# A change to a kernel

A Trainium2 kernel in raw Bass. Each change is traced through the code before it is run; then its result is given, and at the end why.

## The inputs

From the reference program:

~~~python
D_MODEL = 1024
BATCH = 1
SEQ = 512
DEPTH = 2
GRID_W = 64
CTX_LEN = 256
N_AB = (DEPTH + 1) // 2
N_C = DEPTH // 2
A_HEADS = 8
A_KV_HEADS = 2
A_HEAD_DIM = 64
A_WIDTH = A_HEADS * A_HEAD_DIM
A_KV_WIDTH = A_KV_HEADS * A_HEAD_DIM
WINDOW = 128
Q_BLOCK = WINDOW
ROPE_BASE = 10000.0
B_WIDTH = D_MODEL // 2
CONV_W = 3
AB_IN_WIDTH = 2 * A_WIDTH + 2 * A_KV_WIDTH + 4 * B_WIDTH
AB_OUT_WIDTH = A_WIDTH + B_WIDTH
C_HEADS = 8
C_KEY_DIM = 128
C_VAL_DIM = D_MODEL // C_HEADS
C_F_WIDTH = C_HEADS * C_KEY_DIM
C_I_WIDTH = C_HEADS * C_VAL_DIM
C_IN_WIDTH = 3 * C_F_WIDTH + 2 * C_I_WIDTH
CHUNK = 32
DEEPNORM_ALPHA = (2 * DEPTH) ** 0.25
DEEPNORM_BETA = (8 * DEPTH) ** -0.25
LN_EPS = 1e-5
RMS_EPS = 1e-6
N_EVEN = (DEPTH + 1) // 2
N_ODD = DEPTH // 2
HEAD_DIM = 64
ATT_HEADS = D_MODEL // (2 * HEAD_DIM)
ATT_WIDTH = ATT_HEADS * HEAD_DIM
ROPE_DIM = HEAD_DIM // 4
ROPE_THETA = 500000.0
DILATED_BRANCHES = ((128, 1), (512, 4), (2048, 16))
ATT_BLOCK = 128
NEG_INF = -1e30
def setup_inputs(seed=0):
    out = dict(first_inputs(seed))
    for name, value in second_inputs(seed + 1).items():
        if name != "x":
            out[name + "_2"] = value
    return out
def setup_inputs(seed=0):
    import zlib
    import numpy as np
    out = dict(_drawn_inputs(seed))
    spreads = {}
    factors = {'ctx': 3.771,
     'sink_ab': 64.0,
     'gnorm_c': 6.724,
     's5_a_re_2': 200.0,
     'rg_conv_b_2': 3.287,
     'rg_b_r_2': 62.602,
     'rg_b_i_2': 26.327,
     's5_a_im_2': 30.32,
     's5_log_dt_2': 36.08,
     's5_b_re_2': 42.248,
     's5_b_im_2': 40.176,
     's5_c_re_2': 41.632,
     's5_c_im_2': 40.872}
    for name, (base, spread) in spreads.items():
        noise = np.random.default_rng([zlib.crc32(name.encode()), seed]).standard_normal(out[name].shape)
        drawn = base * np.exp(spread * noise) if base else spread * noise
        out[name] = __import__('jax').numpy.asarray(drawn.astype(out[name].dtype))
    for name, factor in factors.items():
        out[name] = (out[name] * factor).astype(out[name].dtype)
    return out
~~~

## The kernel

This version passes the check below. Parts that the changes do not touch are left out, as marked.

~~~python
from contextlib import ExitStack
import numpy as np
import concourse.bass as bass
from concourse import mybir
F32 = mybir.dt.float32
U32 = mybir.dt.uint32
I32 = mybir.dt.int32
ALU = mybir.AluOpType
ACT = mybir.ActivationFunctionType
AX = mybir.AxisListType
P = 128
D = 1024
KD = D // P
L = 512
LC = 256
TL = L // P
# ... lines 17 to 27 left out
WC = 256
# ... lines 29 to 54 left out
    for qt in range(TL):
# ... lines 56 to 100 left out
def program(nc, a, out, stop=99):
    lay, tw = table_layout()
    ctx = ExitStack()
    with ctx:
        sems = {}
        def sem(name):
            if name not in sems:
                sems[name] = ctx.enter_context(nc.semaphore(name))
            return sems[name]
# ... lines 110 to 125 left out
        VEC = view(take_words(256), 256, name="vectors")
        MOD = view(take_words(96), 2, 24, 2, name="mods")
        SM = view(take_words(512), 512, name="small")
# ... lines 129 to 131 left out
        GT = view(gt_at, 2, D, name="gate_rows")
        x_at = take_words(6 * D)
        X = view(x_at, 6, D, name="resid")
# ... lines 135 to 144 left out
        emptied = {"v": sem("dve_emptied"), "a": sem("act_emptied")}
# ... lines 146 to 158 left out
        APB = view(w + 14608, 2, 640, name="a_probs")
        APT = view(w + 15888, 2, 640, name="a_probs_t")
# ... lines 161 to 301 left out
        def read_of(label):
            _, e, k = units[label]
            return emptied[e], k
# ... lines 305 to 310 left out
        def fill_of(label):
            return filled, units[label][0] + 1
        def bank(label):
            return ring[units[label][0] % 3]
# ... lines 315 to 325 left out
        block = ctx.enter_context(nc.Block())
        V_C, V_CC, V_BADA, V_CONV, V_NPRE, V_NFFN = 0, 8, 16, 64, 76, 92
        V_D, V_RCW, V_RCB, V_BR, V_BI, V_LAM = 128, 132, 164, 172, 180, 188
# ... lines 329 to 340 left out
        def cols(wap, c0, n=WC, k0=0, kt=KD):
            return [(0, n, wap[k0 * P:(k0 + kt) * P, c0:c0 + n].rearrange("(k p) n -> p k n", p=P))]
# ... lines 343 to 360 stand in the diff
                b = [(L, TL, None), (L + P, TL + 1, None)]
                if qt < TL:
                    if qt > 0:
                        b.append(((qt - 1) * P, qt - 1, tab("win_lo")))
                    b.append((qt * P, qt, None))
                    if qt < TL - 1:
                        b.append(((qt + 1) * P, qt + 1, tab("win_hi")))
# ... lines 368 to 370 left out
        def att_events(n, fill=()):
            for j in range(0, n + 2, 2):
# ... lines 373 to 381 left out
                for i in (j, j + 1) if j < n else ():
                    if i == j and i in fill:
                        yield "fill", i
# ... lines 385 to 387 left out
                    if i > j and i in fill:
                        yield "fill", i
        HEAD = {"A": (0, 4, 1, 5, 2, 6, 3, 7), "E": tuple(range(HEADS))}
        NT_ATT = {"A": TL + TC, "E": TL}
# ... lines 392 to 397 stand in the diff
            c, l = [TL, TL + 1], list(range(TL))
            return c + l if d == 0 else c[::-1] + l[::-1]
# ... lines 400 to 402 left out
        def _(pe):
            def take(label, engine):
# ... lines 405 to 410 left out
                order.append(label)
                return ring[n % 3]
            def chunk(pieces, kt=KD):
                n = len(chunks)
                s = n % WSLOTS
                chunks.append((pieces, kt))
# ... lines 417 to 419 left out
            def used_with_unit():
                released.append((filled, len(order)))
            def used_now(last):
                last.then_inc(wused, 1)
                released.append((wused, 1 + sum(x is wused for x, _ in released)))
            def gemm_f(name, wt, c0, n, ctx_on, eng, lat_on=True, pieces=None, lhs=None, rhs=HT):
# ... lines 426 to 435 left out
                if ctx_on:
                    ps = take(name + ".ctx", eng)
# ... lines 438 to 555 left out
            def turn_tiles(name, src, tiles, eng, at=None):
                for t in tiles:
                    ps = take(f"{name}{t}", eng)
                    for k in range(KD):
                        x = at(t, k) if at else src[:, t, k * P:(k + 1) * P]
                        last = pe.transpose(ps[:, k * P:(k + 1) * P], x, IDENT)
                    last.then_inc(filled, 1)
            def mod_rows(l, j):
                mod_no[l, j] = len(chunks)
# ... lines 565 to 571 left out
            def mod_turn(l, j):
                pe.wait_ge(*read_of(f"mr{l}.{j}"))
                ps = take(f"mod{l}.{j}", "a")
                for m in range(2):
                    last = pe.matmul(ps[:, 2 * m:2 * m + 2], MR[:, j % 2, m * P:(m + 1) * P], PICK, start=True, stop=True)
                last.then_inc(filled, 1)
            def mod_run(l, j0, j1):
                for j in range(j0, j1):
                    mod_rows(l, j)
                    if j > j0:
                        mod_turn(l, j - 1)
                mod_turn(l, j1 - 1)
            def gate_rows(l, n):
                for j in range(n):
                    pe.wait_ge(sem(f"gate_diag{l}"), j + 1)
                    ps = take(f"gate{l}.{j}", "a")
                    for h in range(2):
                        last = pe.matmul(ps[:, h * 512:(h + 1) * 512], ONES, DG[:, 4 * h:4 * h + 4, :],
                                         start=True, stop=True)
                    last.then_inc(filled, 1)
            def attention(kind, q_of, k_of, v_of, PB, PT, fill=None):
                n = NT_ATT[kind] * HEADS
                for what, i in att_events(n, FILLS[kind]):
# ... lines 595 to 601 stand in the diff
                        for b, (c0, _, mask) in enumerate(blocks):
                            for ps, hd in both:
                                last = pe.matmul(ps[:, b * P:(b + 1) * P], q_of(hd, qt), k_of(hd, c0), start=True, stop=True)
                                if b == len(blocks) - 1:
                                    last.then_inc(filled, 1)
                    elif what == "scores":
                        pass
                    elif what == "turn":
                        pe.wait_ge(sem(f"{kind}_scaled"), i + 1)
                        ps = take(f"{kind}t{i}", "v" if i % 2 else "a")
                        for b in range(len(att_blocks(kind, qt))):
                            last = pe.transpose(ps[:, b * P:(b + 1) * P], PB[:, i % 2, b * P:(b + 1) * P], IDENT)
                        last.then_inc(filled, 1)
                    elif what == "values" and i % 2 == 0:
                        pe.wait_ge(*read_of(f"{kind}t{i}"))
                        pe.wait_ge(*read_of(f"{kind}t{i + 1}"))
                        if kind == "E" and h % 4 == 0:
                            pe.wait_ge(*read_of(f"ev{h // 4}.{qt}"))
                        if place == 0 and qt >= 2:
                            pe.wait_ge(sem(f"{kind}_normed"), qt - 1)
                        blocks = att_blocks(kind, qt)
                        o = obank[qt % 2][:, place // 2 * P:(place // 2 + 1) * P]
                        for b, (_, vt, _) in enumerate(blocks):
                            for x in range(2):
                                last = pe.matmul(o[x * DH:(x + 1) * DH, :], v_of(HEAD[kind][place + x], vt), PT[:, x, b * P:(b + 1) * P],
                                                 start=b == 0, stop=b == len(blocks) - 1)
                                if b == len(blocks) - 1:
                                    last.then_inc(sem(f"{kind}_values"), 1)
# ... lines 630 to 634 left out
            pe.wait_ge(sem("x_in"), 32)
            turn_tiles("h0.", X, range(6), "a")
            pe.wait_ge(sem("silu_c"), 1)
            mod_run(0, 0, 8)
# ... lines 639 to 650 left out
            mod_run(0, 8, 12)
            split_f("ga0", head_columns(768, 0), "a", True, H_HI, H_LO)
            gate_rows(0, 2)
            pe.wait_ge(sem("tables_in"), 32)
            pe.wait_ge(*read_of("kv.ctx"))
            for c, tl in enumerate(([(AQ, 0), (AQ, 1)], [(AQ, 2), (AQ, 3)], [(AKV, 0)])):
                ps = take(f"rope{c}", "v")
                for j, (src, i) in enumerate(tl):
# ... lines 659 to 672 left out
            def y_product(o, t, hi, lo):
                ts = slice(t * P, (t + 1) * P)
                for k in range(KD):
                    pe.matmul(o, Y_HI[:, k, ts], hi[:, k, :], start=k == 0, stop=False)
                    pe.matmul(o, Y_HI[:, k, ts], lo[:, k, :], start=False, stop=False)
                    last = pe.matmul(o, Y_LO[:, k, ts], hi[:, k, :], start=False, stop=k == KD - 1)
# ... lines 679 to 686 stand in the diff
                    pe.wait_ge(sem("y_lo"), t + 1)
                y_product(ps[:, 0:WC], t, *parts_of["y", c]).then_inc(filled, 1)
                if t == TL - 1:
                    used_with_unit()
            def between(unit):
                if unit[0] == "mod":
# ... lines 693 to 698 stand in the diff
                    return
                nm, c, x, m = unit
                if x == 0 and m == 0:
                    parts_of[nm, c] = split_chunk(f"{nm}{c}", cols(wab, dict(AB_BETWEEN)[nm] + c * WC))
                hi, lo = parts_of[nm, c]
                t0, n = ((0, L), (L, LC))[x]
                ps = take(f"{nm}{c}.{x}{m}", "v")
                ms = slice(m * P, (m + 1) * P)
# ... lines 707 to 713 left out
            attention("A", lambda h, qt: AQ[64 * (h // 4):64 * (h // 4) + 64, h % 4, qt * P:(qt + 1) * P],
                      lambda h, c0: AKV[64 * (h // 4):64 * (h // 4) + 64, 0, c0:c0 + P],
                      lambda h, vt: AVT[:, vt, 64 * (h // 4):64 * (h // 4) + 64], APB, APT, between)
            for unit in Y_AFTER:
                y_unit(*unit[1:])
            for c in range(4):
                hi, lo = split_chunk(f"yc0.{c}", head_rows(c))
                ps = take(f"yc0.{c}", "v")
                for t in (4, 5):
                    if c == 0:
                        pe.wait_ge(sem("y_lo"), t + 1)
# ... lines 725 to 739 stand in the diff
            C_PARTS = {"z": 3, "q": 2, "i": 3, "g": 2}
            c_weights = {}
            def product(unit):
                kind, key, part = unit
                if part == 0:
                    c_weights[kind, key] = chunk(cols(wc, C_COLS[kind](key)))
                wv = c_weights[kind, key]
                n = products[unit] = len(products)
                if n >= 2:
                    pe.wait_ge(sem("products_emptied"), n - 1)
                ps = obank[n % 2]
                if kind in "zq" and part < 2:
                    for k in range(KD):
                        last = pe.matmul(ps[:, 0:L], wv[:, k, part * P:(part + 1) * P], HT[:, k, 0:L],
                                         start=k == 0, stop=k == KD - 1)
                elif kind == "z":
                    for m in range(HH):
                        for k in range(KD):
                            last = pe.matmul(ps[:, m * LC:(m + 1) * LC], wv[:, k, m * P:(m + 1) * P], HT[:, k, L:LT],
                                             start=k == 0, stop=k == KD - 1)
                else:
                    for j in range(2):
                        t = 2 * part + j
                        for k in range(KD):
                            last = pe.matmul(ps[:, j * WC:(j + 1) * WC], HT[:, k, t * P:(t + 1) * P], wv[:, k, :],
                                             start=k == 0, stop=k == KD - 1)
                last.then_inc(sem("products_filled"), 1)
                if part == C_PARTS[kind] - 1:
                    released.append((sem("products_filled"), n + 1))
# ... lines 769 to 793 left out
            def turn_heads(hb, ps):
                pe.wait_ge(sem("c_y"), hb + 1)
                for j in range(HH):
                    for t in range(TL):
# ... lines 798 to 804 stand in the diff
                b, q = st % 2, hb % 2
                Q_, I_ = HQ[q], HI[q]
                seq = hg_seq(d)
                slots = c_slots(st)
                def between(i):
                    if slots[i]:
                        product(slots[i])
                pe.wait_ge(sem("hg_ks"), st + 1)
                for part, chs in enumerate((seq[0:4], seq[4:5])):
                    ps = take(f"kt{st}.{part}", "a")
                    for j, ch in enumerate(chs):
# ... lines 816 to 824 left out
                for part, chs in enumerate((seq[0:4], seq[4:5])):
                    pe.wait_ge(*read_of(f"kt{st}.{part}"))
                    ps = take(f"su{st}.{part}", "v")
                    for j, ch in enumerate(chs):
                        for h in range(HH):
                            o = (HH * j + h) * P
                            last = pe.matmul(ps[:, o:o + P], HKT[part][:, HH * j + h, :], I_[:, ch, h * P:(h + 1) * P],
# ... lines 832 to 1070 left out
            for nm, wt in (("r", a["rg_w_r_2"][0]), ("i", a["rg_w_i_2"][0])):
                wv = chunk([(0, WC, wt.rearrange("h (k p) j -> p (h k) j", p=P))])
                for h in range(4):
                    pe.wait_ge(sem("rg_conv"), 2 * h + 2)
                    ps = take(f"rg{nm}{h}", "a")
# ... lines 1076 to 1088 left out
        def _(sp):
            sp.dma_start(TAB[:, 0:TAB_FIRST], a["tables"][:, 0:TAB_FIRST]).then_inc(sem("tables_in"), 16)
            for c0, rows, n in ROWS:
                r = c0 % P
                sp.dma_start(VR[r:r + n, c0 // P, :], rows).then_inc(sem("rows_in"), 16)
            sp.dma_start(X[:, 0:TL, :], a["x"][0].rearrange("(t p) n -> p t n", p=P)).then_inc(sem("x_in"), 16)
            sp.dma_start(X[:, TL:6, :], a["ctx"][0].rearrange("(t p) n -> p t n", p=P)).then_inc(sem("x_in"), 16)
            for n, (pieces, kt) in enumerate(chunks):
                if n == 10:
                    sp.dma_start(TAB[:, TAB_FIRST:tw], a["tables"][:, TAB_FIRST:tw]).then_inc(sem("tables_in"), 16)
                if n >= WSLOTS:
                    sp.wait_ge(*released[n - WSLOTS])
                if n == mod_no[1, 3]:
                    sp.wait_ge(*fill_of("cg1.11"))
                    sp.dma_start(X[:, 0:TL, :], a["x"][0].rearrange("(t p) n -> p t n", p=P)).then_inc(sem("x_in"), 16)
                    sp.dma_start(X[:, TL:6, :], a["ctx"][0].rearrange("(t p) n -> p t n", p=P)).then_inc(sem("x_in"), 16)
                for c0, m, src in pieces:
                    slot = WR[:, n % WSLOTS]
                    if c0 == "rows":
                        p0, p1, k0, k1 = m
                        sp.dma_start(slot[p0:p1, k0:k1, :], src).then_inc(wload[n % WSLOTS], 16)
                        continue
                    sp.dma_start(wide(slot)[:, 0:m, :] if c0 is None else slot[:, 0:kt, c0:c0 + m], src).then_inc(wload[n % WSLOTS], 16)
        @block.scalar
        def _(act):
            ch_ = Chain(act, "act_chain")
            link = ch_.link
            def pair(label, dst, c, ctx_, func=ACT.Copy):
# ... lines 1117 to 1120 left out
            def hi_upto(name):
                while made["a"] <= split_no[name]:
                    i = made["a"]
                    made["a"] += 1
                    slot, kt, w_hi, loaded, count_, by, done, _ = splits[i]
                    if by == "v":
                        continue
                    act.wait_ge(loaded, count_)
                    if i >= 2 and i != split_no["em1.0"]:
                        act.wait_ge(*released[split_chunks[i - 2]])
                    act.activation(w_hi[:, 0:kt, :], WR[:, slot, 0:kt, :], ACT.Copy).then_inc(done, 1)
# ... lines 1132 to 1137 left out
            for j, c0 in enumerate((V_C, V_CC)):
# ... lines 1139 to 1141 left out
            for t in range(6):
                act.wait_ge(*fill_of(f"h0.{t}"))
                act.activation(HT[:, :, t * P:(t + 1) * P], bank(f"h0.{t}")[:, :].rearrange("p (k c) -> p k c", k=KD),
                               ACT.Copy).then_inc(emptied["a"], 1)
            def mod_row_copy(l, j):
                act.wait_ge(*fill_of(f"mr{l}.{j}"))
                if j >= 2:
                    act.wait_ge(*fill_of(f"mod{l}.{j - 2}"))
                act.activation(MR[:, j % 2, :], bank(f"mr{l}.{j}")[:, 0:WC], ACT.Copy).then_inc(emptied["a"], 1)
            def mod_columns(l, j):
                act.wait_ge(*fill_of(f"mod{l}.{j}"))
                for m in range(2):
                    g = 24 * l + 2 * j + m
                    ins = act.activation(MOD[:, l, 2 * j + m, :], bank(f"mod{l}.{j}")[:, 2 * m:2 * m + 2], ACT.Identity,
                                         bias=VEC[:, V_BADA + g:V_BADA + g + 1])
                ins.then_inc(emptied["a"], 1)
            def mod_run(l, j0, j1):
                for j in range(j0, j1):
                    mod_row_copy(l, j)
                    if j > j0:
                        mod_columns(l, j - 1)
                mod_columns(l, j1 - 1)
            def gate_tables():
                for j in range(2):
                    act.wait_ge(*fill_of(f"gate0.{j}"))
                    ps = bank(f"gate0.{j}")
                    act.activation(GT[:, j, :], ps[:, :], ACT.Copy).then_inc(emptied["a"], 1)
            act.wait_ge(sem("bada_ready"), 1)
            mod_run(0, 0, 8)
            hi_upto("q0")
            act.wait_ge(*fill_of("h0.5"))
            for i in range(2 * KD):
                t0, t1 = ((0, L), (L, LT))[i // KD]
                act.wait_ge(sem("h0_made"), i + 1)
                act.activation(H_HI[:, i % KD, t0:t1], HT[:, i % KD, t0:t1], ACT.Copy).then_inc(sem("h_hi"), 1)
            hi_upto("q1")
            for c in range(2):
                for x in (0, 1):
                    pair(f"q{c}" + (".lat", ".ctx")[x], AQ, c, x)
                if c == 0:
                    hi_upto("kv")
            for x in (0, 1):
                pair("kv" + (".lat", ".ctx")[x], AKV, 0, x)
            mod_run(0, 8, 12)
            hi_upto("ga0")
            hi_upto("ga1")
            for x in (0, 1):
                pair("ga0" + (".lat", ".ctx")[x], AGA, 0, x, ACT.Silu)
            gate_tables()
            hi_upto("gb0")
            for x in (0, 1):
                pair("ga1" + (".lat", ".ctx")[x], AGA, 1, x, ACT.Silu)
            hi_upto("gb1")
            for x in (0, 1):
                pair("gb0" + (".lat", ".ctx")[x], AGB, 0, x, ACT.Silu)
            act.wait_ge(*fill_of("vtok"))
            act.activation(AVT[:, :, :], ring[units["vtok"][0] % 3][:, 0:6 * P].rearrange("p (t c) -> p t c", t=6), ACT.Copy).then_inc(emptied["a"], 1)
            hi_upto("bg0")
            for x in (0, 1):
                pair("gb1" + (".lat", ".ctx")[x], AGB, 1, x, ACT.Silu)
            def attention(kind, PB, PT, scale, sink, between, fill=None):
                n = NT_ATT[kind] * HEADS
                for what, i in att_events(n, FILLS[kind]):
# ... lines 1205 to 1211 stand in the diff
                        act.wait_ge(*fill_of(f"{kind}s{i}"))
                        ps = bank(f"{kind}s{i}")
                        act.wait_ge(sem(f"{kind}_max"), i + 1)
                        if i >= 2:
                            act.wait_ge(*fill_of(f"{kind}t{i - 2}"))
                        col = 32 + 16 * (qt % 2) + place
                        ins = act.activation(PB[:, i % 2, 0:nb * P], ps[:, 0:nb * P], ACT.Exp,
                                             bias=SM[:, col:col + 1], scale=scale,
                                             accum_out=SM[:, col + 8:col + 9])
                        ins.then_inc(emptied["a"], 1)
                        if i % 2 and sink:
                            act.wait_ge(sem(f"{kind}_sinkarg"), i // 2 + 1)
                            s0 = 64 + 8 * (qt % 2) + place - 1
                            act.activation(SM[:, s0:s0 + 2], SM[:, s0:s0 + 2], ACT.Exp).then_inc(sem(f"{kind}_sink"), 1)
                    elif what == "turn" and i % 2 == 0:
                        nb = len(att_blocks(kind, qt))
                        act.wait_ge(*fill_of(f"{kind}t{i}"))
                        ps = bank(f"{kind}t{i}")
                        if i >= 2:
                            act.wait_ge(sem(f"{kind}_values"), i - 1)
# ... lines 1232 to 1238 stand in the diff
            def woven(unit):
                if unit[0] == "mod":
# ... lines 1241 to 1280 stand in the diff
                ps = product_bank(unit)
                two = ps[:, :].rearrange("p (t c) -> p t c", t=2)
                if kind == "z" and part < 2:
                    ins = act.activation(HZ[k % 2][:, part, 0:L], ps[:, 0:L], ACT.Copy)
                elif kind == "z":
                    ins = act.activation(HZ[k % 2][:, :, L:LT], two, ACT.Copy)
                elif kind == "q":
                    ins = act.activation(HQ[k % 2][:, part, :], ps[:, 0:L], ACT.Silu)
                elif kind == "i":
                    ins = act.activation(HI[k % 2][:, 2 * part:2 * part + 2, :], two, ACT.Copy)
                else:
                    if unit == G_UNITS[0]:
                        act.wait_ge(sem("hg_w"), 7 * (LAST - 1))
                    ins = act.activation(CG[k][:, 2 * part:2 * part + 2, :], two, ACT.Silu)
                ins.then_inc(sem("products_emptied"), 1)
# ... lines 1296 to 1309 left out
            def state_factors(st):
# ... lines 1311 to 1316 left out
                for h in range(HH):
                    for c in range(TL if d else TL + TC):
                        cs = slice(c * P, (c + 1) * P)
                        last = act.activation((HT_ if d else HZ)[b][:, h, cs], HP[b][:, h, cs], ACT.Exp, scale=-1.0, bias=PL[b][:, h, c:c + 1])
# ... lines 1321 to 1336 left out
                    act.dma_start(SROW[48:64, 32 * s:32 * s + 32], a["s5_d_2"][0].rearrange("(j g) c -> j (g c)", g=2)).then_inc(sem("s5_rows_in"), 16)
            def heads_hi(hb):
# ... lines 1339 to 1346 stand in the diff
                take_product(("q", 0, part))
            take_product(("i", 0, 0))
# ... lines 1349 to 1351 left out
            take_product(("i", 0, 1))
            take_product(("i", 0, 2))
            for st, (hb, d) in enumerate(STEPS):
                more = st + 1 < len(STEPS)
                slots = c_slots(st)
                def between(i):
                    if slots[i]:
                        take_product(slots[i])
                if st:
                    act.wait_ge(*fill_of(f"su{st - 1}.1"))
                for part, n in enumerate((4 * HH, HH)):
                    act.wait_ge(*fill_of(f"kt{st}.{part}"))
                    act.activation(HKT[part][:, :, :], bank(f"kt{st}.{part}")[:, 0:n * P].rearrange("p (h c) -> p h c", h=n),
                                   ACT.Copy).then_inc(emptied["a"], 1)
# ... lines 1366 to 1398 left out
            for k, nm in enumerate(("re", "im")):
                act.dma_start(SCRAW[k], a[f"s5_c_{nm}_2"][0].rearrange("(i g) c p -> (g c) i p", i=4)).then_inc(sem("s5_c_in"), 16)
                act.dma_start(SBRAW[k], a[f"s5_b_{nm}_2"][0].rearrange("(j g) p c -> (g p) j c", g=2)).then_inc(sem("s5_b_in"), 16)
# ... lines 1402 to 1422 left out
            def square_x(n, t, junk):
                act.wait_ge(sem(f"x{n + 1}_ready"), t + 1)
                act.activation(junk[:, t % junk.shape[1], :], X[:, t, :], ACT.Square, scale=INV_SQRT_D, accum_out=X_SUM(t)).then_inc(sem("x_squares"), 1)
# ... lines 1426 to 1443 left out
            def s5_weights(k):
                act.wait_ge(*fill_of(f"sw{k}1"))
                act.activation(SWT[k][:, 8:16, :], bank(f"sw{k}1")[:, :].rearrange("p (j c) -> p j c", j=8),
                               ACT.Copy).then_inc(emptied["a"], 1)
# ... lines 1448 to 1452 left out
            for c in range(2):
                act.wait_ge(*fill_of(f"eu{c}"))
                act.activation(U_TOK[:, 8 * c:8 * c + 8, :, :].rearrange("p j s c -> p s j c"),
                               bank(f"eu{c}")[:, :].rearrange("p (s j c) -> p s j c", s=CH, j=8), ACT.Copy).then_inc(emptied["a"], 1)
            for k in range(2):
                s5_weights(k)
            for k in range(2):
                act.activation(SBR4[k][:, :, :, :], SBB[k].unsqueeze(2).to_broadcast([P, PAIRS, CH, SC_]),
                               ACT.Copy).then_inc(sem("s5_rep"), 1)
# ... lines 1462 to 1469 left out
            def e_woven(unit):
                if unit[0] == "ev":
                    _, c, t = unit
                    act.wait_ge(*fill_of(f"ev{c}.{t}"))
                    act.activation(EV[:, t, c * WC:(c + 1) * WC], bank(f"ev{c}.{t}")[:, 0:WC], ACT.Copy).then_inc(emptied["a"], 1)
# ... lines 1475 to 1484 left out
            def y_hi_e(t):
# ... lines 1486 to 1489 left out
                act.activation(E_HI[:, :, ts], EY[:, :, ts], ACT.Copy).then_inc(sem("ey_hi"), 1)
# ... lines 1491 to 1507 left out
            def x_hi_parts(index):
                for t in range(TL):
                    ts = slice(t * P, (t + 1) * P)
                    act.wait_ge(*read_of(f"n{index + 2}.{t}"))
                    act.activation(X_HI[:, :, ts], NT[:, :, ts], ACT.Copy).then_inc(sem("x_hi"), 1)
            def ffn(l, n):
                x_hi_parts(2 * l)
                for step, (what, half, c) in enumerate(ffn_steps()):
                    if what == "pair":
# ... lines 1517 to 1523 left out
                        act.activation(F_HI[c - HALVES[half][0]][:, :, :], FSG[:, q % 2], ACT.Copy).then_inc(sem("f_hi"), 1)
                    else:
                        if half == 0:
                            for g in range(2):
                                act.wait_ge(*fill_of(f"fm{l}0{c}.{g}"))
                                act.activation(FX[:, 2 * g:2 * g + 2, c * 512:(c + 1) * 512],
                                               bank(f"fm{l}0{c}.{g}")[:, :].rearrange("p (t c) -> p t c", t=2), ACT.Copy).then_inc(emptied["a"], 1)
# ... lines 1531 to 1546 left out
            def gate(nm, h, dst, func, scale, bias):
                act.wait_ge(*fill_of(f"rg{nm}{h}"))
# ... lines 1549 to 1571 left out
            def out_hi(t):
                act.wait_ge(sem("rg_out"), t + 1)
                act.activation(R_HI[:, t, :], RM[:, t, :], ACT.Copy).then_inc(sem("rg_out_hi"), 1)
# ... lines 1575 to 1593 left out
        def _(dve):
# ... lines 1595 to 1603 left out
            def modulated(l, name, tiles):
                for t in tiles:
                    dve.wait_ge(*fill_of(f"{name}{t}"))
                    ps = bank(f"{name}{t}")
                    j = 0 if t < TL else 1
                    for k in range(KD):
                        ins = dve.tensor_scalar(HT[:, k, t * P:(t + 1) * P], ps[:, k * P:(k + 1) * P], MOD[:, l, 8 + k, j:j + 1],
                                                MOD[:, l, k, j:j + 1], ALU.mult, ALU.add)
                    ins.then_inc(emptied["v"], 1)
# ... lines 1613 to 1620 left out
            def layer_norm(k, name, t0, t1, bc_count, between=None):
# ... lines 1622 to 1629 left out
                dve.wait_ge(sem("ln_root"), k)
# ... lines 1631 to 1684 left out
            def conv_part(i, x):
                s0, n, d0 = ((0, L, 0), (L + 2, LC, L))[x]
                acc = ACV[:, i % 2, d0:d0 + n]
                wcol = lambda j: VEC[:, V_CONV + 4 * j + i:V_CONV + 4 * j + i + 1]
                link(dve.tensor_scalar(acc, AU[:, i, s0:s0 + n], wcol(0), None, ALU.mult))
                for j in (1, 2):
                    link(dve.scalar_tensor_tensor(out=acc, in0=AU[:, i, s0 + j:s0 + j + n], scalar=wcol(j), in1=acc,
# ... lines 1692 to 1701 stand in the diff
                    if c == 0 and t == 0:
                        dve.wait_ge(sem("x_in"), 64)
                    join_part(f"y0.{c}.{t}", c, t, 1, ATMP)
                    return
                nm, c, x, m = unit
                i = 2 * c + m
                t0, n = ((0, L), (L, LC))[x]
                label = f"{nm}{c}.{x}{m}"
                if nm == "bg" and c == 0 and x == 0 and m == 0:
                    dve.wait_ge(*read_of("gb1.ctx"))
                dve.wait_ge(*fill_of(label))
                ps = bank(label)[:, 0:n]
                if nm == "bg":
                    ins = dve.tensor_tensor(AGB[:, i, t0:t0 + n], AGB[:, i, t0:t0 + n], ps, ALU.mult)
                else:
                    u = AU[:, i, 1:1 + L] if x == 0 else AU[:, i, L + 3:L + 3 + LC]
# ... lines 1718 to 1723 stand in the diff
            def add_window(qt, scores):
                if qt >= TL:
# ... lines 1726 to 1730 left out
                elif qt == 0:
# ... lines 1732 to 1734 left out
            def attention(kind, PB, PT, scale, sink, finish, fill=None):
                n = NT_ATT[kind] * HEADS
                for what, i in att_events(n, FILLS[kind]):
# ... lines 1738 to 1744 stand in the diff
                        dve.wait_ge(filled, nu + 1)
                        col = 32 + 16 * (qt % 2) + place
# ... lines 1747 to 1749 left out
                        else:
                            add_window(qt, scores)
                            link(dve.tensor_reduce(SM[:, 80:81], scores, AX.X, ALU.max))
                        ins = dve.tensor_scalar(SM[:, col:col + 1], SM[:, 80:81], -scale,
                                                SM[:, 8 + place:9 + place] if sink else None,
# ... lines 1755 to 1757 left out
                        if i % 2 and sink:
                            s0, b0, p0 = 64 + 8 * (qt % 2) + place - 1, col - 1, place - 1
                            dve.tensor_tensor(SM[:, s0:s0 + 2], SM[:, p0:p0 + 2], SM[:, b0:b0 + 2], ALU.add).then_inc(sem(f"{kind}_sinkarg"), 1)
                    elif what == "scale":
                        nb, d0 = len(att_blocks(kind, qt)), 40 + 16 * (qt % 2) + place
                        dve.wait_ge(*read_of(f"{kind}s{i + 1}"))
                        if sink:
                            dve.wait_ge(sem(f"{kind}_sink"), i // 2 + 1)
                            s0 = 64 + 8 * (qt % 2) + place
# ... lines 1767 to 1773 left out
                    elif what == "turn" and i % 2:
# ... lines 1775 to 1780 left out
                    elif what == "finish":
# ... lines 1782 to 1785 left out
                ag = AGA[:, :, qt * P:(qt + 1) * P]
                return dve.tensor_tensor(ag, o, ag, ALU.mult)
            attention("A", APB, APT, 0.125, True, finish_a, ab_unit)
# ... lines 1789 to 1800 stand in the diff
            def abs_z(st):
                z = HZ[st % 2]
# ... lines 1803 to 2098 left out
            def out_weighted(i, name, c, t, G):
                dve.wait_ge(*tile_done(name, c, t))
                dve.wait_ge(sem("part_squares"), 8 * i + 4 * c + t + 1)
                cs = slice(c * 512, (c + 1) * 512)
# ... lines 2103 to 2279 left out
            def hi_upto(name):
                while made["v"] <= split_no[name]:
                    i = made["v"]
                    made["v"] += 1
                    slot, kt, w_hi, loaded, count_, by, done, _ = splits[i]
                    if by == "a":
                        continue
                    dve.wait_ge(loaded, count_)
                    dve.wait_ge(*released[split_chunks[i - 2]])
                    dve.tensor_copy(w_hi[:, 0:kt, :], WR[:, slot, 0:kt, :]).then_inc(done, 1)
# ... lines 2290 to 2292 left out
            def ffn(l, i, count):
# ... lines 2294 to 2299 left out
                for what, half, c in ffn_steps():
# ... lines 2301 to 2319 left out
                    cs = slice(c * 512, (c + 1) * 512)
# ... lines 2321 to 2347 left out
            lam, sp = VEC[:, V_LAM:V_LAM + 8], SM[:, 216:224]
            dve.tensor_scalar(HALF_BI, VEC[:, V_BI:V_BI + 8], 0.5, None, ALU.mult)
            dve.scalar_tensor_tensor(out=sp, in0=lam, scalar=-1.0, in1=lam, op0=ALU.mult, op1=ALU.max).then_inc(sem("lam_abs"), 1)
# ... lines 2351 to 2355 left out
            dve.tensor_scalar(SM[:, 232:240], sp, -8.0, None, ALU.mult).then_inc(sem("rg_sp"), 1)
# ... lines 2357 to 2405 left out
        def _(pool):
# ... lines 2407 to 2431 left out
            for qt in range(6):
# ... lines 2433 to 2437 left out
                pool.wait_ge(sem("y_hi"), qt + 1)
# ... lines 2439 to 2470 left out
            def s5_tables():
# ... lines 2472 to 2491 left out
                doubled(slice(8, PAIRS), 6).then_inc(sem("s5_tables"), 1)
                pool.wait_ge(sem("s5_tables"), 1)
            def x_lo_parts(index):
                for t in range(TL):
                    ts = slice(t * P, (t + 1) * P)
                    pool.wait_ge(sem("x_hi"), TL * index + t + 1)
# ... lines 2498 to 2548 left out
            for t in range(TL):
                pool.wait_ge(sem(f"x{last}_ready"), t + 1)
                pool.dma_start(out[0, t * P:(t + 1) * P, :], X[:, t, :]).then_inc(sem("out_written"), 16)
# ... lines 2552 to 2569 left out
~~~

## The check

Each version is built for the chip and then run in the instruction-level simulator with its race detector on. The run must end, and the outputs must be finite and agree with the reference within bounds. A version can fail by a data race, a semaphore race, a deadlock, NaN or inf, wrong values, a read of memory that it has not written, or a refusal by the build. The simulator fills memory that was never written with NaN and refuses most reads of bytes that still belong to an earlier tile.

## Change 1, to the kernel above

~~~diff
--- before.py
+++ after.py
@@ -343,18 +343,31 @@
         AB_GATES = (("ga", 768), ("gb", 2816))
         AB_BETWEEN = (("bg", 1792), ("xb", 1280), ("cg", 2304))
         AB_UNITS = [(nm, c, x, m) for nm, _ in AB_BETWEEN for c in range(2) for x in range(2) for m in range(2)]
-        AB_STEPS = 32
+        Y_UNITS = [("y", c, t) for c in range(4) for t in range(TL)]
+        Y_AFTER = Y_UNITS[-3:]
+        MOD_FIRST = 9
+        a_woven = []
+        for nm, c, x, m in AB_UNITS:
+            a_woven.append((nm, c, x, m))
+            if (nm, c, x) == ("cg", 1, 1):
+                a_woven += [("y_hi", 2 * m), ("y_hi", 2 * m + 1)]
+            if (x, m) == (1, 1):
+                a_woven.append(("mod", sum(u[0] == "mod" for u in a_woven)))
+        for unit in Y_UNITS[:-3]:
+            a_woven.append(unit)
+            if unit[2] == TL - 1:
+                a_woven.append(("mod", sum(u[0] == "mod" for u in a_woven)))
+        a_woven.append(("last_mod",))
+        def fill_cost(unit):
+            if unit[0] in ("y_hi", "last_mod"):
+                return 0
+            return 2 * KD if unit[0] == "mod" else 3 * KD * (2 if unit[0] != "y" and unit[2] == 0 else 1)
+        A_PLACES = 24
+        a_costs = [fill_cost(u) for u in a_woven]
         AB_FILL = {}
-        for u, unit in enumerate(AB_UNITS):
-            AB_FILL[u * AB_STEPS // len(AB_UNITS)] = unit
-        MOD_FIRST = 6
-        for j in range(MOD_FIRST):
-            AB_FILL[AB_STEPS + j] = ("mod", j)
-        Y_UNITS = [("y", c, t) for c in range(4) for t in range(TL)]
-        Y_WOVEN = 48 - AB_STEPS - MOD_FIRST
-        for u in range(Y_WOVEN):
-            AB_FILL[AB_STEPS + MOD_FIRST + u] = Y_UNITS[u]
-        Y_AFTER = Y_UNITS[Y_WOVEN:]
+        for u, unit in enumerate(a_woven):
+            place = min(A_PLACES - 1, A_PLACES * (2 * sum(a_costs[:u]) + a_costs[u]) // (2 * sum(a_costs)))
+            AB_FILL.setdefault(2 * place, []).append(unit)
         mod_no = {}
         def att_blocks(kind, qt):
             if kind == "A":
@@ -392,6 +405,7 @@
         E_FILL = {0: ("ev", 0, 0), 1: ("s5y",), 2: ("ev", 1, 0), 3: ("yt",), 4: ("glu", 0), 6: ("glu", 1), 8: ("ev", 0, 1),
                   10: ("ev", 1, 1), 12: ("glu", 2), 14: ("glu", 3), 16: ("ev", 0, 2), 18: ("ev", 1, 2), 20: ("ev", 0, 3),
                   22: ("ev", 1, 3), 26: ("em", 0), 28: ("em", 1), 30: ("em", 2)}
+        E_FILL = {i: [unit] for i, unit in E_FILL.items()}
         E_WOVEN = 3
         FILLS = {"A": AB_FILL, "E": E_FILL}
         def hg_seq(d):
@@ -595,7 +609,8 @@
                     qt, place = divmod(i, HEADS)
                     h = HEAD[kind][place]
                     if what == "fill":
-                        fill(FILLS[kind][i])
+                        for unit in FILLS[kind][i]:
+                            fill(unit)
                     elif what == "scores" and i % 2 == 0:
                         blocks = att_blocks(kind, qt)
                         both = [(take(f"{kind}s{i + x}", "a"), HEAD[kind][place + x]) for x in range(2)]
@@ -679,8 +694,6 @@
                 return last
             def y_unit(c, t):
                 if t == 0:
-                    if c == 0:
-                        mod_turn(1, MOD_FIRST - 1)
                     parts_of["y", c] = split_chunk(f"y0.{c}", head_rows(c))
                 ps = take(f"y0.{c}.{t}", "v")
                 if c == 0:
@@ -693,6 +706,10 @@
                     if unit[1]:
                         mod_turn(1, unit[1] - 1)
                     mod_rows(1, unit[1])
+                    return
+                if unit[0] == "last_mod":
+                    mod_turn(1, MOD_FIRST - 1)
+                if unit[0] in ("y_hi", "last_mod"):
                     return
                 if unit[0] == "y":
                     y_unit(*unit[1:])
@@ -725,15 +742,14 @@
                     last = y_product(ps[:, (t - 4) * WC:(t - 3) * WC], t, hi, lo)
                 last.then_inc(filled, 1)
                 used_with_unit()
+            for t in range(TL):
+                pe.wait_ge(sem("x1_ready"), t + 1)
+                turn_tiles("h1.", X, (t,), "va"[t % 2])
             mod_run(1, MOD_FIRST, 12)
             if stop <= 1:
                 return
-            for t in range(6):
-                pe.wait_ge(sem("x1_ready"), t + 1)
-                turn_tiles("h1.", X, (t,), "va"[t % 2])
-            gate_rows(1, 1)
-            pe.wait_ge(*read_of("h1.4"))
-            pe.wait_ge(*read_of("h1.5"))
+            pe.wait_ge(*read_of("h1.2"))
+            pe.wait_ge(*read_of("h1.3"))
             wc = a["w_in_c"][0]
             C_COLS = {"z": lambda key: 1024 * (1 + key % 2) + (key // 2) * WC, "q": lambda key: key * WC,
                       "i": lambda key: 3072 + key * WC, "g": lambda key: 4096 + key * WC}
@@ -798,7 +814,16 @@
                         h = HH * hb + j
                         last = pe.transpose(ps[:, j * L + t * P:j * L + (t + 1) * P], HO[:, t, h * P:(h + 1) * P], IDENT)
                 last.then_inc(filled, 1)
-            for kind in "zqi":
+            product(("z", 0, 0))
+            product(("z", 0, 1))
+            for t in (4, 5):
+                pe.wait_ge(sem("x1_ready"), t + 1)
+                turn_tiles("h1.", X, (t,), "va"[t % 2])
+            gate_rows(1, 1)
+            pe.wait_ge(*read_of("h1.4"))
+            pe.wait_ge(*read_of("h1.5"))
+            product(("z", 0, 2))
+            for kind in "qi":
                 for part in range(C_PARTS[kind]):
                     product((kind, 0, part))
             for st, (hb, d) in enumerate(STEPS):
@@ -1205,7 +1230,8 @@
                     qt, place = divmod(i, HEADS)
                     h = HEAD[kind][place]
                     if what == "fill":
-                        fill(FILLS[kind][i])
+                        for unit in FILLS[kind][i]:
+                            fill(unit)
                     elif what == "scores":
                         nb = len(att_blocks(kind, qt))
                         between(i)
@@ -1232,7 +1258,7 @@
                         act.activation(PT[:, i % 2, 0:nb * P], ps[:, 0:nb * P], ACT.Copy).then_inc(emptied["a"], 1)
             def y_hi(qt):
                 ts = slice(qt * P, (qt + 1) * P)
-                act.wait_ge(sem("conv"), 8)
+                act.wait_ge(sem("conv"), 6 if qt < TL else 8)
                 act.wait_ge(sem("A_normed"), qt + 1)
                 act.activation(Y_HI[:, :, ts], AY[:, :, ts], ACT.Copy).then_inc(sem("y_hi"), 1)
             names = [f"{nm}{c}" for nm, _ in AB_BETWEEN for c in range(2)]
@@ -1241,40 +1267,40 @@
                     if unit[1]:
                         mod_columns(1, unit[1] - 1)
                     mod_row_copy(1, unit[1])
-                    if unit[1] == MOD_FIRST - 1:
-                        hi_upto("y0.0")
+                elif unit[0] == "last_mod":
+                    mod_columns(1, MOD_FIRST - 1)
+                elif unit[0] == "y_hi":
+                    y_hi(unit[1])
                 elif unit[0] == "y":
-                    if unit[1:] == (0, 0):
-                        mod_columns(1, MOD_FIRST - 1)
                     if unit[2] == 0:
                         hi_upto(f"y0.{unit[1] + 1}" if unit[1] < 3 else "yc0.0")
-                elif unit[2:] == (0, 0) and unit[:2] != ("cg", 1):
-                    hi_upto(names[names.index(f"{unit[0]}{unit[1]}") + 1])
-            attention("A", APB, APT, 0.125, True, lambda i: y_hi(i - 36) if 36 <= i < 40 else None, woven)
+                elif unit[2:] == (0, 0):
+                    hi_upto((names + ["y0.0"])[names.index(f"{unit[0]}{unit[1]}") + 1])
+            attention("A", APB, APT, 0.125, True, lambda i: None, woven)
             for qt in range(4, 6):
                 y_hi(qt)
             for unit in Y_AFTER:
                 woven(unit)
-            hi_upto("yc0.3")
             def ln_root(k, t0, t1):
                 act.wait_ge(sem("ln_var"), k)
                 act.activation(SM[:, 96 + t0:96 + t1], SM[:, 96 + t0:96 + t1], ACT.Sqrt).then_inc(sem("ln_root"), 1)
-            ln_root(1, 0, 4)
-            ln_root(2, 4, 6)
-            mod_run(1, MOD_FIRST, 12)
-            for t in (1, 3, 5):
+            def h1_tile(t):
                 act.wait_ge(*fill_of(f"h1.{t}"))
                 j = 0 if t < TL else 1
                 for k in range(KD):
                     ins = act.activation(HT[:, k, t * P:(t + 1) * P], bank(f"h1.{t}")[:, k * P:(k + 1) * P], ACT.Identity,
                                          bias=MOD[:, 1, k, j:j + 1], scale=MOD[:, 1, 8 + k, j:j + 1])
                 ins.then_inc(emptied["a"], 1)
+            hi_upto("yc0.2")
+            ln_root(1, 0, 4)
+            hi_upto("yc0.3")
+            h1_tile(1)
+            h1_tile(3)
+            mod_run(1, MOD_FIRST, 12)
+            ln_root(2, 4, 6)
             if stop <= 1:
                 return
             act.dma_start(GN, a["gnorm_c"][0].rearrange("(p o) -> p o", o=1)).then_inc(sem("gn_in"), 16)
-            act.wait_ge(*fill_of("gate1.0"))
-            ps = bank("gate1.0")
-            act.activation(GT[:, 0, :], ps[:, :], ACT.Copy).then_inc(emptied["a"], 1)
             def take_product(unit):
                 kind, k, part = unit
                 act.wait_ge(*product_filled(unit))
@@ -1339,8 +1365,13 @@
                 act.wait_ge(*fill_of(f"cy{hb}"))
                 act.activation(C_HI[:, HH * hb:HH * hb + HH, :], bank(f"cy{hb}")[:, :].rearrange("p (j t) -> p j t", j=HH),
                                ACT.Copy, scale=GN).then_inc(sem("cy_hi"), 1)
-            for part in range(3):
-                take_product(("z", 0, part))
+            take_product(("z", 0, 0))
+            take_product(("z", 0, 1))
+            h1_tile(5)
+            act.wait_ge(*fill_of("gate1.0"))
+            ps = bank("gate1.0")
+            act.activation(GT[:, 0, :], ps[:, :], ACT.Copy).then_inc(emptied["a"], 1)
+            take_product(("z", 0, 2))
             keys(0)
             log1p_exp(0)
             for part in range(2):
@@ -1692,10 +1723,7 @@
                                                   op0=ALU.mult, op1=ALU.add))
                 dve.tensor_tensor(AGB[:, i, d0:d0 + n], acc, AGB[:, i, d0:d0 + n], ALU.mult).then_inc(sem("conv"), 1)
             def ab_unit(unit):
-                if unit[0] == "mod":
-                    if unit[1] < 4:
-                        for x in range(2):
-                            conv_part(unit[1], x)
+                if unit[0] in ("mod", "y_hi", "last_mod"):
                     return
                 if unit[0] == "y":
                     _, c, t = unit
@@ -1718,6 +1746,8 @@
                     ins = dve.tensor_copy(u, ps) if nm == "xb" else dve.tensor_tensor(u, u, ps, ALU.mult)
                 ins.then_inc(emptied["v"], 1)
                 dve.wait_ge(*read_of(label))
+                if nm == "cg":
+                    conv_part(i, x)
             def dil_row(qt):
                 off = P * (qt * (qt + 1) // 2)
                 return tab("dil", off, off + (qt + 1) * P)
@@ -1738,7 +1768,8 @@
                     qt, place = divmod(i, HEADS)
                     h = HEAD[kind][place]
                     if what == "fill":
-                        fill(FILLS[kind][i])
+                        for unit in FILLS[kind][i]:
+                            fill(unit)
                     elif what == "scores":
                         nb = len(att_blocks(kind, qt))
                         nu, e, k = units[f"{kind}s{i}"]
@@ -1789,12 +1820,13 @@
             for unit in Y_AFTER:
                 ab_unit(unit)
             layer_norm(1, "x1", 0, 4, 32, lambda t: join_part(f"yc0.{t}", t, 4, 2, ATMP))
+            modulated(1, "h1.", (0, 2))
             layer_norm(2, "x1", 4, 6, 32)
             dve.wait_ge(*read_of("mod1.11"))
             gate_diag(1, 1)
             if stop <= 1:
                 return
-            modulated(1, "h1.", (0, 2, 4))
+            modulated(1, "h1.", (4,))
             QS = 128.0 ** -0.5
             DEC = [SM[:, 128 + 12 * b:140 + 12 * b].rearrange("p (h c) -> p h c", h=HH) for b in range(2)]
             PL = [SM[:, 352 + 12 * b:364 + 12 * b].rearrange("p (h c) -> p h c", h=HH) for b in range(2)]
~~~

### Trace

1. The hunks, in order:
   - Fill table: `AB_FILL` now holds lists, built from `a_woven`. `MOD_FIRST` goes 6 to 9. One ("mod", j) follows each (nm, c) group and each full y group. `Y_AFTER` is the last three y units.
   - `E_FILL` values become one-element lists.
   - PE `attention` loops over the list.
   - `y_unit` loses `mod_turn(1, MOD_FIRST - 1)`; PE `between` gains "last_mod" and "y_hi".
   - PE: h1 turns for tiles 0 to 3 move before `mod_run(1, MOD_FIRST, 12)`.
   - PE: h1 tiles 4 and 5 and `gate_rows` move between z products.
   - ACT: list loop, `conv` threshold 6 for qt < TL, y_hi as fill units, `h1_tile`, gate copy moved.
   - DVE: conv moves into the cg units, list loop, `modulated` split (0, 2) and (4,).
   - SP has no hunk.

2. Costs. A group (nm, c) costs 48 + 48 + 24 + 24 = 144, plus 16 for its mod, so 160. Six groups make 960. Thirteen y units at 24 give 312, and three more mods give 48. The total is 1320, so place = floor(centre / 55). The mod count is 6 + 3 = 9, equal to `MOD_FIRST`, and `mod_run(1, 9, 12)` finishes j = 9 to 11. That numbering closes.

3. Order of the fill units by place:
   - First: bg0 x0 m0 at centre 24, place 0, key 0. Mod 0 has centre 152, place 2.
   - Middle: mod 3 has centre 632, place 11, key 22. (cg, 0, 0, 0) has centre 664, place 12, key 24. (cg, 1, 0, 0) has centre 824, place 14. (cg, 1, 1, 1) has centre 932, place 16, key 32.
   - Last: ("y", 3, 0) at 1308, place 23; last_mod gives 24, clamped to 23, key 46.

   Places never decrease and lists keep order, so the sequence is bg0, mod0, bg1, mod1, xb0, mod2, xb1, mod3, cg0, mod4, cg1, mod5, then y. Keys are even and at most 46, which matches `if i == j and i in fill` with n = 48.

4. Does `conv` at 6 cover the latent columns? The cg units run `conv_part(i, x)` in the order (0,0), (1,0), (0,1), (1,1), (2,0), (3,0), (2,1), (3,1). Six increments include x = 0 for all four i. `y_hi(qt)` for qt < 4 reads columns below 512, so the threshold suffices. `conv_part` reads `AU` after `dve.wait_ge(*read_of(label))`, which covers the product just written. This closes.

5. Is y_hi placed after its norms? y_hi 0 and 1 sit at centre 920, place 16, key 32; y_hi 2 and 3 at 944, place 17, key 34. `act.wait_ge(sem("A_normed"), qt + 1)` needs 4 for qt = 3, whose last head is i = 31. The loop `for j in range(0, n + 2, 2)` has one trailing trip, which fits the pair's values falling one trip later, at j = 32. The exact event lines are left out; nothing printed contradicts this.

6. The weight stream. PE numbers chunks as it traces: `mod_no[l, j] = len(chunks)` in `mod_rows`, and for cg, `parts_of[nm, c] = split_chunk(...)` at x == 0 and m == 0. With the order of step 3, the chunk of mod 3 is numbered before the chunks of cg0, mod4 and cg1. The old table placed every AB unit at keys 0 to 31 and mods at 32 to 37, so there cg1 was numbered before mod 3.

7. What consumes these numbers? SP walks `for n, (pieces, kt) in enumerate(chunks)` and runs
   `if n == mod_no[1, 3]:`
   `sp.wait_ge(*fill_of("cg1.11"))`
   before the two X reloads and before issuing that chunk's own DMA. These lines are unchanged. Can "cg1.11" be filled at that point? `fill_of` returns `filled, units[label][0] + 1`, so the wait needs the increment of the unit ("cg", 1, 1, 1). That unit multiplies with hi and lo made from the cg1 chunk.

8. The cg1 chunk has an index n greater than `mod_no[1, 3]`. Its DMA is issued by this same SP loop, after the wait. Could another engine load it? The printed chunk loads are only `sp.dma_start(... wload[n % WSLOTS], 16)`; ACT's DMAs carry rows, `gnorm_c` and s5 tensors. Could prefetch have loaded it? SP prefetch runs ahead of PE by slots but not ahead of its own queue, and the wait stands in that queue.

9. Play it out. SP loads chunks up to xb1, then reaches n = `mod_no[1, 3]` and waits on `filled`. PE proceeds through the xb1 units. At ("mod", 3) it needs the mod 3 chunk, which SP issues only after the wait. So `mr1.3` is never filled, and neither are cg0 or cg1. `filled` is increased by PE in unit order, and its value stays below the index of cg1.11 plus one, because the units mr1.3, cg0.*, mr1.4 and cg1.* all come first. SP never continues. ACT stops at the `fill_of` of mr1.3 and DVE at later scores. The cycle is SP to PE to SP, with no dependence on timing.

10. Can another increment satisfy the wait? Every counted unit increments `filled` once, and the next one is missing. No.

11. The remaining places, briefly. `product(("z", 0, 0))` and `product(("z", 0, 1))` read `HT[:, k, 0:L]`, tiles 0 to 3. The waits for h1.2 and h1.3 cover these, since each engine evacuates its own parity in order. Part 2 reads L:LT after the h1.4 and h1.5 waits. ACT takes parts 0 and 1 and then h1.5 and the gate copy, in the same order as PE. DVE's `read_of("mod1.11")` precedes `gate_diag`, while ACT runs `mod_run` before `ln_root(2, ...)`; PE runs it before h1.4, so no second cycle appears. `modulated(1, "h1.", (0, 2))` reads MOD columns up to 8 + 7 = 15, written by mod units 0 to 7, all woven before. These close.

12. Weighing. No earlier fault appears on the path through xb1. The simulator may stop. The forecast is that the kernel hangs at SP's wait for cg1.11, since mod 3 was moved in front of cg0 and cg1 while the X reload stayed tied to `mod_no[1, 3]`. This is certain on every schedule.

Verdict before the run: it deadlocks (chance of passing: 3 in 100).

### Result

The version deadlocked.

~~~text
DeadlockException: Deadlock detected!
simulate(): machine quiescent with 55 timeline(s) still parked — deadlock:
  core 0 I-10752: parked on SemWait { wait: SyncWait { sync_type: semaphore, id: 100, ant_name: Some("psum_filled"), wait_mode: sem_ge_imm, wait_value: Some(150), wait_reg: None }, receive_overhead_ns: 0 }
  core 0 I-11373: parked on SemWait { wait: SyncWait { sync_type: semaphore, id: 103, ant_name: Some("weights0"), wait_mode: sem_ge_imm, wait_value: Some(256), wait_reg: None }, receive_overhead_ns: 4 }
  core 0 I-13256: parked on SemWait { wait: SyncWait { sync_type: semaphore, id: 100, ant_name: Some("psum_filled"), wait_mode: sem_ge_imm, wait_value: Some(110), wait_reg: None }, receive_overhead_ns: 7 }
  core 0 I-16227: parked on SemWait { wait: SyncWait { sync_type: semaphore, id: 107, ant_name: Some("w_hi_act"), wait_mode: sem_ge_imm, wait_value: Some(12), wait_reg: None }, receive_overhead_ns: 35 }
[cut]
~~~

## Trying a fix

Step 9 found this: the parked `psum_filled` wait for 150 is likely SP's for `cg1.11`, with `weights0` 256 PE's wait for an unissued chunk; the message names no engines and is cut. The reload must follow cg1's chunk: `mod_no[1, 5]` is the next one.

~~~diff
--- before.py
+++ after.py
@@ -1124,5 +1124,5 @@
                 if n >= WSLOTS:
                     sp.wait_ge(*released[n - WSLOTS])
-                if n == mod_no[1, 3]:
+                if n == mod_no[1, 5]:
                     sp.wait_ge(*fill_of("cg1.11"))
                     sp.dma_start(X[:, 0:TL, :], a["x"][0].rearrange("(t p) n -> p t n", p=P)).then_inc(sem("x_in"), 16)
~~~

Mod 5 is numbered right after cg1, so every chunk that `cg1.11` needs is issued before the wait, and X is still reloaded before `y0.0.0` needs `x_in` 64. The wait keeps its protection of X. The risk is a fault the hang hid: `ln_root(1, 0, 4)` before `hi_upto("yc0.3")` is safe only if `layer_norm` joins yc0.3 after its root, in left-out lines, and the `y_hi` writes at a lower `conv` count could meet a shared buffer. Chance of passing: 77 in 100.

The patched version deadlocked.

~~~text
DeadlockException: Deadlock detected!
simulate(): machine quiescent with 52 timeline(s) still parked — deadlock:
  core 0 I-10760: parked on SemWait { wait: SyncWait { sync_type: semaphore, id: 100, ant_name: Some("psum_filled"), wait_mode: sem_ge_imm, wait_value: Some(150), wait_reg: None }, receive_overhead_ns: 0 }
  core 0 I-11456: parked on SemWait { wait: SyncWait { sync_type: semaphore, id: 104, ant_name: Some("weights1"), wait_mode: sem_ge_imm, wait_value: Some(256), wait_reg: None }, receive_overhead_ns: 4 }
  core 0 I-13447: parked on SemWait { wait: SyncWait { sync_type: semaphore, id: 100, ant_name: Some("psum_filled"), wait_mode: sem_ge_imm, wait_value: Some(142), wait_reg: None }, receive_overhead_ns: 7 }
  core 0 I-13449: parked on DeviceAcquire { device: Engine { engine: DVE, component: WAIT_STAGE }, role: OTHER, parts: DeviceParts { mask: 65535, mode: 0 } }
[cut]
~~~

### A second try, on top of the first

The first patch fell short: it counted PE's need of chunks and missed ACT's lookahead. At ("cg", 1, 0, 0) `woven` calls `hi_upto("y0.0")`, and `act.wait_ge(loaded, count_)` needs the y0.0 chunk, numbered right after mod 5. SP still stands before mod 5 on `psum_filled` 150, that is `cg1.11`. So `weights1` 256 is likely ACT's wait for y0.0, and 142 likely DVE's for a unit PE cannot fill; the message names only DVE's wait stage and is cut. With ACT parked, ring slots it should empty stay full and PE never reaches `cg1.11`. The change set this off by weaving mods between groups and asking for y0.0 at cg1. The reload must follow y0.0's chunk: `mod_no[1, 6]` is the next chunk, still before y0.1, which `hi_upto` asks for only after cg1.

~~~diff
--- before.py
+++ after.py
@@ -1124,5 +1124,5 @@
                 if n >= WSLOTS:
                     sp.wait_ge(*released[n - WSLOTS])
-                if n == mod_no[1, 5]:
+                if n == mod_no[1, 6]:
                     sp.wait_ge(*fill_of("cg1.11"))
                     sp.dma_start(X[:, 0:TL, :], a["x"][0].rearrange("(t p) n -> p t n", p=P)).then_inc(sem("x_in"), 16)
~~~

Chunks mod 5 and y0.0 now go out before SP's wait, so ACT passes `hi_upto("y0.0")` and PE reaches `cg1.11`. DVE's `x_in` 64 wait at ("y", 0, 0) holds only if no slot release before mod 6 needs that unit; with at least two slots none does. Untested beyond: `ln_root(1, 0, 4)` ahead of `hi_upto("yc0.3")`, and the lowered `conv` count. These left-out lines are the main doubt. Chance of passing: 77 in 100.

The patched version passed the check.

The run confirms the reload's new place; it was not run on a chip. The patch cures the cycle and keeps the weave; mod 6 and the X reload now queue behind `cg1.11`. The first try gave `weights0` 256 to PE, which is false: the wait is ACT's, at `hi_upto("cg0")`. The doubts about `ln_root` and the `conv` count guessed at left-out lines; the run passed with both, but tested neither alone.

## Why change 1 failed

One queue issues in order, by the SP loop itself. A wait in it must therefore follow every chunk that the awaited event depends on through any engine, those converted ahead by `hi_upto` included. Before the change every AB unit preceded the layer-1 mods, `woven` excluded ("cg", 1) from the lookahead, and y0.0 was converted only at the last woven mod. A chip would hang too, by the same semaphore cycle (not run).

The trace in hindsight. The forecast of a deadlock was right. Steps 6 to 8 decided it: chunk order against `mod_no[1, 3]`.

Step 9 is false in its play-out. "PE proceeds through the xb1 units" and "ACT stops at the `fill_of` of mr1.3": ACT stops earlier, at ("xb", 1, 0, 0), key 18, in `hi_upto("cg0")`. From there it empties no more banks of the three in `ring`, so xb1.11 and mod 3, both at key 22, are not reached. The parked wait for 110 agrees: counting back from cg1.11's 150, with two score and two turn units for each pair of heads and two units for each mod, xb1.00 is 107 and xb1.11 is 118.

The closing sentence of step 9, "The cycle is SP to PE to SP", is therefore wrong for the cycle that formed: it runs from SP to ACT to PE and back to SP. Step 12's "No earlier fault appears on the path through xb1" misses the same ACT wait. The first try followed step 9 and met another such wait at ("cg", 1, 0, 0), two groups later.

Step 5 rested partly on left-out event lines. The failing run left steps 4, 5 and 11 untested; the patched version keeps those parts and passes.

To carry over. When fill units are reordered, compare the new chunk numbering with every wait placed in the loader's queue, and follow early conversions such as `hi_upto`, which need a chunk one unit group ahead.
